# A change to a kernel

A Trainium2 kernel in raw Bass for eight cores. Each change is traced through the code before it is run; then its result is given, and at the end why.

## The inputs

From the reference program:

~~~python
D_MODEL = 2048
BATCH = 4
SEQ = 4096
DEPTH = 1
PLE_DIM = 256
D_FF = 4 * D_MODEL
EPS = 1e-6
GLA_HEADS = 4
GLA_KEY_W = D_MODEL // 4
GLA_VAL_W = D_MODEL // 2
GLA_DK = GLA_KEY_W // GLA_HEADS
GLA_DV = GLA_VAL_W // GLA_HEADS
GATE_RANK = 16
GATE_TAU = 16.0
CHUNK = 64
SB_W = D_MODEL // 2
SB_DH = 128
SB_HEADS = SB_W // SB_DH
SB_BLOCK = 128
IN_SPLITS = (GLA_KEY_W, GLA_KEY_W, GLA_VAL_W, GATE_RANK, GLA_VAL_W,
             SB_W, SB_W, SB_W, D_MODEL, D_MODEL)
IN_W = sum(IN_SPLITS)
kernel_name = "hybrid_gla_stickbreaking_gated_block"
def setup_inputs(seed: int = 0) -> dict:
    key = jax.random.key(seed)
    ks = jax.random.split(key, 20)
    def w(k, shape, fan_in):
        return jax.random.normal(k, shape, jnp.float32) * (fan_in ** -0.5)
    def gain(k, n):
        return 1.0 + 0.02 * jax.random.normal(k, (DEPTH, n), jnp.float32)
    return {
        "x": jax.random.normal(ks[0], (BATCH, SEQ, D_MODEL), jnp.float32),
        "p": jax.random.normal(ks[1], (DEPTH, BATCH, SEQ, PLE_DIM), jnp.float32),
        "norm_mix_pre": gain(ks[2], D_MODEL),
        "norm_mix_post": gain(ks[3], D_MODEL),
        "w_in": w(ks[4], (DEPTH, D_MODEL, IN_W), D_MODEL),
        "w_gate_up": w(ks[5], (DEPTH, GATE_RANK, GLA_KEY_W), GATE_RANK),
        "b_gate": 0.1 * jax.random.normal(ks[6], (DEPTH, GLA_KEY_W), jnp.float32),
        "gla_norm": gain(ks[7], GLA_DV),
        "w_branch_gla": w(ks[8], (DEPTH, GLA_VAL_W, D_MODEL), GLA_VAL_W),
        "w_branch_sb": w(ks[9], (DEPTH, SB_W, D_MODEL), SB_W),
        "w_out": w(ks[10], (DEPTH, D_MODEL, D_MODEL), D_MODEL),
        "norm_mlp_pre": gain(ks[11], D_MODEL),
        "norm_mlp_post": gain(ks[12], D_MODEL),
        "w_mlp_up": w(ks[13], (DEPTH, D_MODEL, D_FF), D_MODEL),
        "w_mlp_down": w(ks[14], (DEPTH, D_FF, D_MODEL), D_FF),
        "norm_ple": gain(ks[15], D_MODEL),
        "w_ple_gate": w(ks[16], (DEPTH, D_MODEL, D_MODEL), D_MODEL),
        "w_ple_proj": w(ks[17], (DEPTH, PLE_DIM, D_MODEL), PLE_DIM),
    }
~~~

## The kernel

This version passes the check below. Parts that the changes do not touch are left out, as marked.

~~~python
import numpy as np
import concourse.bass as bass
import concourse.mybir as mybir
from concourse.bass_utils import run_bass_kernel_spmd
from contextlib import ExitStack
F32 = mybir.dt.float32
BF16 = mybir.dt.bfloat16
AF = mybir.ActivationFunctionType
ALU = mybir.AluOpType
EPS = 1e-6
SCALE = float(128 ** -0.5)
NSLOT = 5
NA = 24
G_PRE, G_POST, G_MPRE, G_MPOST, G_PLE, G_GLA = 0, 16, 32, 48, 64, 80
class Counts:
    def __init__(self, nc, es, known):
        self.nc, self.es, self.known = nc, es, known
        self.sem, self.value, self.event = {}, {}, {}
    def get(self, name):
        if name not in self.sem:
            self.sem[name] = self.es.enter_context(self.nc.semaphore(name))
            self.value[name] = 0
        return self.sem[name]
    def sig(self, name, *keys):
        s = self.get(name)
        self.value[name] += 1
        for k in keys:
            self.event[k] = (name, self.value[name])
        return s, 1
    def dma(self, name, *keys):
        s = self.get(name)
        self.value[name] += 16
        for k in keys:
            self.event[k] = (name, self.value[name])
        return s, 16
    def at(self, *key):
        if self.known is None:
            return None
        return self.known[key]
class Queue:
    def __init__(self, eng, counts):
        self.eng, self.counts, self.had = eng, counts, {}
    def wait_ge(self, event):
        if event is not None:
            name, value = event
            if self.had.get(name, 0) < value:
                self.had[name] = value
                self.eng.wait_ge(self.counts.get(name), value)
class Plan:
    def __init__(self):
        self.items = []
        self.bank, self.before, self.in_bank = {}, {}, {}
        self.panels, self.panel_no, self.panel_end = [], {}, {}
        self.banks, self.turn = (0, 1, 2), 0
        self.late, self.att, self.aux = [], [], []
        self.att_rate = self.att_due = self.aux_rate = self.aux_due = 0.0
    def take(self, tile, bank=None):
        if bank is None:
            bank = self.banks[self.turn % len(self.banks)]
            self.turn += 1
        self.bank[tile] = bank
        self.before[tile] = self.in_bank.get(bank)
        self.in_bank[bank] = tile
    def use_panel(self, key, tile):
        if key not in self.panel_no:
            self.panel_no[key] = len(self.panels)
            self.panels.append(key)
        self.panel_end[self.panel_no[key]] = tile
    def put_att(self):
        for it in self.att.pop(0):
            if it[0] == "z":
                self.take(("z", it[1], it[2]), 3 + it[2] % 2)
            elif it[0] == "av" and it[8]:
                self.take(("head", it[1], it[3]), 5 + it[3] % 2)
            self.items.append(it)
    def some_att(self, n):
        for _ in range(min(n, len(self.att))):
            self.put_att()
    def put_aux(self):
        self.items.append(self.aux.pop(0))
    def step(self):
        for e in self.late:
            e[0] -= 1
        due = [e[1] for e in self.late if e[0] <= 0]
        self.late = [e for e in self.late if e[0] > 0]
        self.items += due
        self.att_due = self.att_due + self.att_rate if self.att else 0.0
        while self.att and self.att_due >= 1:
            self.att_due -= 1
            self.put_att()
        self.aux_due = self.aux_due + self.aux_rate if self.aux else 0.0
        while self.aux and self.aux_due >= 1:
            self.aux_due -= 1
            self.put_aux()
    def flush(self):
        while self.late:
            self.items.append(self.late.pop(0)[1])
    def tile(self, tile, atoms, keys, late=0):
        self.take(tile)
        for n, k in enumerate(keys):
            self.use_panel(k, tile + ("half",) if len(keys) == 2 and n == 0 else tile)
        for a in range(atoms):
            self.items.append(("mm", tile, a, a == atoms - 1))
            if late and a == atoms - 1:
                self.late.append([late - 1, ("plus", tile)])
                self.late.append([late, ("late", tile)])
            self.step()
    def small(self, tile, bank=None):
        self.take(tile, bank)
        self.items.append(tile)
    def attend(self, J):
        steps, n_kv = [], 0
        for h in range(8):
            for Jk in range(J, -1, -1):
                for hb in (1, 0):
                    for m in (3, 2, 1, 0):
                        m8 = 4 * hb + m
                        diag = Jk == J
                        steps.append((h, n_kv, m, 128 * (m8 // 2) if diag else 0, diag and m % 2 == 1, diag and m8 == 7, Jk == 0 and m8 == 0))
                    n_kv += 1
        out = [[("z", J, 0) + steps[0]]]
        for i, s in enumerate(steps):
            out.append([("c", J, i) + s] + ([("z", J, i + 1) + steps[i + 1]] if i + 1 < len(steps) else []))
            out.append([("av", J, i) + s])
        return out
    def prep(self, T):
        return [("x", T, c) for c in range(16)]
    def sums(self, T):
        self.small(("x_sum", T))
        self.small(("x_col", T))
    def assign_slots(self):
        free = [(i, None) for i in range(NSLOT)]
        self.slot, self.slot_before, self.load_at = [], [], {}
# ... lines 134 to 136 left out
        def load(where):
            while free and len(self.slot) < len(self.panels):
                s, n = free.pop(0)
                self.load_at.setdefault(where, []).append(len(self.slot))
                self.slot.append(s)
                self.slot_before.append(n)
        load(-1)
        for where, it in enumerate(self.items):
# ... lines 145 to 158 left out
def halves(J):
    return [(h, Jk, hb) for h in range(8) for Jk in range(J, -1, -1) for hb in (1, 0)]
def make_plan():
    P = Plan()
    put = P.items.append
# ... lines 164 to 170 left out
        for c, it in enumerate(P.prep(0)):
# ... lines 172 to 177 left out
    def proj(J, t):
        own = t == 1
        first = (J, t) == (0, 0)
        if first:
            first_tile()
        else:
            P.sums(2 * J + t)
            P.tile(("glr", J, t), 4, [])
        if J >= 2 and not own:
            for h in range(8):
                P.tile(("sk", J, t, h), 4, [("sk", h // 2, J, t)])
        for half in range(2):
            for blk in range(4):
                if half or not first:
                    P.tile(("gv", J, t, half, blk), 4, [("gv", 2 * half, J, t), ("gv", 2 * half + 1, J, t)])
            if half == 0:
                for blk in range(4):
                    P.small(("gl", J, t, blk))
        if own:
            for c in range(8):
                P.tile(("go", J, t, c), 4, [("go", c // 2, J, t)], late=2)
        for g in range(2):
            for h in (2 * g, 2 * g + 1):
                P.small(("bt", J, t, h))
            for h in (2 * g, 2 * g + 1):
                P.tile(("gk", J, t, h), 4, [("gk", g, J, t)])
            if own:
                for h in (2 * g, 2 * g + 1):
                    P.tile(("gq", J, t, h), 4, [("gq", g, J, t)])
        for blk in range(4):
            P.small(("ktr", J, t, blk))
        gla = []
        if own:
            for b in range(4):
                gla += [[("kv", J, 2 * b)], [("sc", J, 2 * b + 1)], [("o", J, 2 * b + 1)], [("ss", J, 2 * b + 1), ("kv", J, 2 * b + 1)], [], []]
        def gla_step():
            for it in gla.pop(0) if gla else []:
                if it[0] in ("sc", "ss"):
                    P.take(it, 3)
                else:
                    for b2 in range(2):
                        P.take(it + (b2,), (4 if it[0] == "kv" else 6) + b2)
                put(it)
        for h in range(8):
            if J < 2 or own:
                P.tile(("sk", J, t, h), 4, [("sk", h // 2, J, t)])
                gla_step()
        for half in range(2):
            for blk in range(4):
                P.tile(("sv", J, t, half, blk), 4, [("sv", 2 * half, J, t), ("sv", 2 * half + 1, J, t)])
                gla_step()
        if own:
            for h in range(8):
                P.tile(("sq", J, t, h), 4, [("sq", h // 2, J, t)])
                gla_step()
            put(("gla_end", J))
    def norm_tiles(J, w, tile):
        def stats(b):
            put(("nr", J, w, b))
            put(("nf", J, w, b))
        def turn(b):
            for half in range(2):
                P.small(("nt", J, w, b, half))
        for b in range(4):
            tile(b)
            if b >= 2:
                turn(b - 2)
            stats(b)
        P.some_att(4)
        turn(2)
        P.some_att(4)
        turn(3)
    def norm_rest(J, w, n):
        if n < 4:
            put(("nq", J, w, n))
    def dense(J):
        put(("load_r", J))
        put(("load_g", J, 0, 0))
        put(("load_g", J, 0, 1))
        for fp in range(8):
            for nm in ("ga", "gb"):
                for c in (2 * fp, 2 * fp + 1):
                    P.tile((nm, J, c), 4, [(nm, fp, J, 0)], late=2)
            for nm in ("ya", "yb"):
                for c in (2 * fp, 2 * fp + 1):
                    P.tile((nm, J, c), 2, [("br", fp, J, 0)])
        put(("load_x", J))
        for fc in range(4):
            def out_tile(b):
                if b == 1 and 0 < fc < 3:
                    put(("load_g", J, 0, fc + 1))
                P.tile(("out", J, fc, b), 4, [("out", 2 * fc, J, 0), ("out", 2 * fc + 1, J, 0)])
# ... lines 270 to 274 left out
        for q in range(4):
# ... lines 276 to 278 left out
            for i in range(16):
                P.tile(("up", J, q, i), 4, [("up", 8 * q + i // 2, J, 0)])
# ... lines 281 to 285 left out
            for fc in range(4):
                def dn_tile(b):
# ... lines 288 to 290 left out
                    P.tile(("dn", J, q, fc, b), 4, [("dn", 8 * q + 2 * fc, J, 0), ("dn", 8 * q + 2 * fc + 1, J, 0)])
# ... lines 292 to 307 left out
            P.aux, P.aux_rate = P.prep(2 * J + 4), 0.27
        before = None
        for fc in range(4):
            for b in range(4):
                norm_rest(J, 1, 4 * fc + b)
                P.tile(("pg", J, fc, b), 4, [("pg", 2 * fc, J, 0), ("pg", 2 * fc + 1, J, 0)], late=2)
                if before:
# ... lines 315 to 321 left out
            P.put_aux()
    for J in range(4):
        if J != 1:
            P.aux, P.aux_rate = P.prep(2 * J + 1), 0.15
            proj(J, 0)
        else:
            P.aux, P.aux_rate = P.prep(3), 0.15
            P.att, P.att_rate, P.att_due = P.attend(0), 1.25, 0.0
            proj(1, 0)
            while P.att:
                P.put_att()
# ... lines 333 to 340 left out
            continue
        P.banks = (0, 1, 2, 7)
        P.att = P.attend(J)
        P.att_rate, P.att_due = len(P.att) / 800.0, 0.0
        put(("att_begin", J))
        dense(J - 1)
        while P.att:
            P.put_att()
        P.banks = (0, 1, 2)
    P.banks = (0, 1, 2, 7)
# ... lines 351 to 353 left out
def program(nc, es, counts):
    sig, at = counts.sig, counts.at
    plan = make_plan()
    def dram(name, shape, dt=F32, kind="ExternalInput"):
        return nc.dram_tensor(name, shape, dt, kind=kind).ap()
    xs = dram("xs", [8, 128, 8192])
# ... lines 360 to 377 left out
    def sb(name, shape, dt):
        return es.enter_context(nc.sbuf_tensor(name, shape, dt))
    ring = [sb("ring%d" % i, [128, 4096], BF16) for i in range(NSLOT)]
    xst = [sb("xst%d" % i, [128, 512], F32) for i in range(4)]
    rb = [sb("rb%d" % i, [128, 512], F32) for i in range(2)]
    acc = sb("acc", [128, 512], F32)
    sqt = sb("sqt", [128, 512], F32)
    H = sb("H", [128, 2048], F32)
# ... lines 386 to 391 left out
    gains = sb("gains_sb", [128, 96], F32)
# ... lines 393 to 404 left out
    def carve(a, kb, shape, dt):
        nbytes = int(np.prod(shape[1:])) * (4 if dt == F32 else 2)
        lo = int(kb * 1024)
        v = area[a][0:shape[0], lo // 2: (lo + nbytes) // 2]
        if dt == F32:
            v = v.bitcast(F32)
        if len(shape) == 3:
            v = v.rearrange("p (a b) -> p a b", a=shape[1])
        elif len(shape) == 4:
            v = v.rearrange("p (a b c) -> p a b c", a=shape[1], b=shape[2])
        return v
    S = ("S0", "S1")
# ... lines 417 to 420 left out
    gst = [[carve(s, 24 + 2 * i, [128, 512], F32) for i in range(4)] for s in S]
# ... lines 422 to 429 left out
    gv = [carve("B", 8 * t, [128, 4, 1024], BF16) for t in range(2)]
# ... lines 431 to 444 left out
    silu_g = carve("W", 0, [128, 8, 512], BF16)
# ... lines 446 to 452 left out
    Ab = [carve("W", 8 + i, [128, 512], BF16) for i in range(2)]
    Kt = [carve("W", 10 + 2 * i, [128, 2, 256], BF16) for i in range(3)]
    Vt = [carve("W", 11 + 2 * i, [128, 2, 2, 128], BF16) for i in range(3)]
    rbg = carve("B", 16, [128, 512], F32)
    ps = [es.enter_context(nc.psum_tensor("ps%d" % i, [128, 512], F32)) for i in range(8)]
    def bank(tile):
        return ps[plan.bank[tile]]
    def on_act(tile):
        return tile[-1] % 2 == 0
    def hs_of(J, wh, b):
        return hs1[b % 2] if wh == 0 else hs2[J % 2][b]
    def res_of(J, wh, b):
        return (xb if wh == 0 else h1b)[J % 2][b]
    def r_col(T, blk):
        return st[:, 80 + 4 * (T % 2) + blk:81 + 4 * (T % 2) + blk]
    def ff(fc):
        return slice(512 * fc, 512 * fc + 512)
    def u_of(J, t):
        return (uO if t else uN)[J % 2]
    def panel(key):
        return ring[plan.slot[plan.panel_no[key]]]
    def dma_wait_panel(key):
        return at("panel", plan.panel_no[key])
    def psum_free(tile):
        return at("free", plan.before[tile]) if plan.before[tile] is not None else None
    def rb_read(T):
        J, t = T // 2, T % 2
        ev = [at("free", ("sk", J, t, h)) for h in range(8)] + [at("free", ("sv", J, t, 1, blk)) for blk in range(4)]
        if t:
            ev += [at("r_out", J)] + [at("free", ("sq", J, t, h)) for h in range(8)]
        return ev
    def tensor_program():
        pe = Queue(nc.tensor, counts)
        mm = nc.tensor.matmul
        for it in plan.items:
            kind = it[0]
            if kind == "mm":
# ... lines 490 to 495 left out
                if stage in ("gv", "sv"):
                    t, half, blk = tile[2:]
                    U = u_of(J, t)
# ... lines 499 to 503 left out
                elif stage == "glr":
                    t = tile[2]
                    U = u_of(J, t)
# ... lines 507 to 510 left out
                elif stage in ("ya", "yb"):
                    c = tile[2]
                    n = 8
                    O = oaT[J % 2] if stage == "ya" else qob[J % 2]
# ... lines 515 to 539 left out
                else:
                    c = tile[-1]
                    if stage in ("gk", "gq", "go", "sk", "sq"):
                        R = u_of(J, tile[2])
                        key = (stage, c // 2, J, tile[2])
                        pe.wait_ge(at("u", 2 * J + tile[2], 4 * a + 3))
                    elif stage in ("ga", "gb"):
                        R = uO[J % 2]
                        key = (stage, c // 2, J, 0)
                    else:
                        R = u2
# ... lines 551 to 565 left out
            elif kind == "x_mm":
# ... lines 567 to 570 left out
                for tl in tiles:
                    if tl[0] == "glr":
                        inst = mm(bank(tl)[0:16, :], wglr[:, c * 16:(c + 1) * 16], uN[0][:, c, :], start=c == 0, stop=c == 15)
                    else:
                        blk = tl[4]
                        pe.wait_ge(dma_wait_panel(key))
                        inst = mm(bank(tl)[:], uN[0][:, c, blk * 128:(blk + 1) * 128], panel(key)[:, (c % 8) * 512:(c % 8 + 1) * 512], start=c == 0, stop=c == 15)
                if c == 15:
                    inst.then_inc(*sig("pe_tile", *[("tile", tl) for tl in tiles]))
            elif kind == "x_sum":
                T = it[1]
# ... lines 582 to 585 left out
            elif kind == "x_col":
                T = it[1]
# ... lines 588 to 702 left out
    def scalar_program():
        ac = Queue(nc.scalar, counts)
        act = nc.scalar.activation
        ac.wait_ge(at("gains"))
        squares = []
        def squares_free(*keys):
            for k in squares:
                ac.wait_ge(at(*k))
            squares[:] = keys
        for it in plan.items:
            kind = it[0]
            if kind == "x":
                T, c = it[1:]
                src = xst[c % 4][:]
                ac.wait_ge(at("x_in", T, c))
                if c == 0:
                    ac.wait_ge(at("tile", ("x_col", T - 1)) if T else None)
                    act(out=acc[:], in_=src, func=AF.Square).then_inc(*sig("act_x", ("x_sqd", T, c)))
                else:
                    squares_free(("x_acc", T, c))
                    act(out=sqt[:], in_=src, func=AF.Square).then_inc(*sig("act_x", ("x_sqd", T, c)))
            elif kind == "x_sum":
                T = it[1]
# ... lines 726 to 732 left out
            elif kind == "x_col":
                T = it[1]
# ... lines 735 to 737 left out
                ac.wait_ge(at("c_ln", T))
                act(out=rc, in_=rc, func=AF.Exp, scale=-0.5).then_inc(*sig("act_x", ("x_rc", T)))
            elif kind == "held" and it[1][0] == "gv":
                gv_out(ac, it[1])
            elif kind == "mm" and it[3]:
# ... lines 743 to 747 left out
                elif stage == "go":
                    c = tile[3]
                    ac.wait_ge(at("go_z", J, c))
                    act(out=o[:], in_=gst[J % 2][c % 4], func=AF.Exp, scale=-1.0).then_inc(*sig("act_out", ("sig_e", tile)))
                elif stage == "sv" and on_act(tile):
                    t, half, blk = tile[2:]
                    ac.wait_ge(at("tile", tile))
                    ac.wait_ge(at("qd", J, t, 3) if t else at("ki", J, t, 3))
                    ac.wait_ge(at("x_rc", 2 * J + t))
                    act(out=vst[:, half, blk, :], in_=o[:], func=AF.Copy, scale=r_col(2 * J + t, blk)).then_inc(*sig("act_out", ("free", tile)))
                elif stage in ("ga", "gb"):
                    c = tile[2]
                    i = 4 * (c // 2 % 2) + 2 * (stage == "gb") + c % 2
                    ac.wait_ge(at("free", tile))
                    act(out=sg[i], in_=sg[i], func=AF.Exp, scale=-1.0).then_inc(*sig("act_out", ("sig_e", tile)))
                elif stage == "out":
                    fc, b = tile[2:]
# ... lines 765 to 780 left out
                        act(out=mB[b][:, ff(fc)], in_=o[:], func=AF.Copy, scale=st[:, 36 + b:37 + b]).then_inc(*sig("act_out", ("free", tile)))
                    if q == 3:
                        ac.wait_ge(at("free", tile))
# ... lines 784 to 793 left out
                    act(out=pt[J % 2][n % 4], in_=o[:], func=AF.Exp, scale=st[:, 36 + b:37 + b]).then_inc(*sig("act_out", ("free", tile), ("sig_e", tile)))
# ... lines 795 to 812 left out
            elif kind == "nq":
# ... lines 814 to 816 left out
                for fc in range(4):
                    squares_free(("h_sq_c", J, wh, b, fc))
                    act(out=junk[:], in_=mB[b][:, ff(fc)], func=AF.Square, scale=2048 ** -0.5, accum_out=st[:, 16 + 4 * b + fc:17 + 4 * b + fc]).then_inc(
                        *sig("act_norm", ("h_sq_c", J, wh, b, fc), *([("h_sq", J, wh, b)] if fc == 3 else [])))
                ac.wait_ge(at("h_sq", J, wh, b))
# ... lines 822 to 824 left out
                ac.wait_ge(at("hms_ln", J, wh, b))
                act(out=st[:, 48 + b:49 + b] if wh else st[:, 36 + b:37 + b], in_=st[:, 44 + b:45 + b], func=AF.Exp, scale=-0.5 if wh else -1.0).then_inc(*sig("act_norm", ("hr", J, wh, b) if wh else ("r2", J, wh, b)))
            elif kind == "late":
                tile = it[1]
                stage, J = tile[:2]
                if stage == "go":
                    t_ = bank(tile)[:]
                elif stage == "pg":
                    t_ = pt[J % 2][tile[3]]
                else:
                    t_ = sg[4 * (tile[2] // 2 % 2) + 2 * (stage == "gb") + tile[2] % 2]
                ac.wait_ge(at("sig_1", tile))
                act(out=t_, in_=t_, func=AF.Ln).then_inc(*sig("act_out", ("sig_l", tile)))
                ac.wait_ge(at("sig_l", tile))
                act(out=t_, in_=t_, func=AF.Exp, scale=-1.0).then_inc(*sig("act_out", ("sig", tile)))
            elif kind == "gl":
                J, t, blk = it[1:]
# ... lines 842 to 893 left out
    def gv_out(ac, tile):
        J, t, half, blk = tile[1:]
        if on_act(tile):
            ac.wait_ge(at("tile", tile))
            ac.wait_ge(at("y_out", J - 2, t) if J >= 2 else None)
            ac.wait_ge(at("x_rc", 2 * J + t))
            nc.scalar.activation(out=gv[t][:, blk, half * 512:(half + 1) * 512], in_=bank(tile)[:], func=AF.Copy, scale=r_col(2 * J + t, blk)).then_inc(*sig("act_out", ("free", tile)))
    def vector_program():
        dv = Queue(nc.vector, counts)
        V = nc.vector
        stt, tt = V.scalar_tensor_tensor, V.tensor_tensor
# ... lines 905 to 909 left out
        def gv_out_v(tile):
            J, t, half, blk = tile[1:]
            if not on_act(tile):
                dv.wait_ge(at("tile", tile))
                dv.wait_ge(at("y_out", J - 2, t) if J >= 2 else None)
                dv.wait_ge(at("x_rc", 2 * J + t))
                V.tensor_scalar(out=gv[t][:, blk, half * 512:(half + 1) * 512], in0=bank(tile)[:], scalar1=r_col(2 * J + t, blk), scalar2=None, op0=ALU.mult).then_inc(*sig("dve_out", ("free", tile)))
        def glr_out(tile):
            J, t = tile[1:]
            dv.wait_ge(at("tile", tile))
            dv.wait_ge(at("glr_ones", J, t))
            dv.wait_ge(at("x_r", 2 * J + t))
            tt(out=glrT1[0:16, :], in0=bank(tile)[0:16, :], in1=rb[t][0:16, :], op=ALU.mult).then_inc(*sig("dve_out", ("free", tile), ("glr", J, t)))
        for it in plan.items:
            kind = it[0]
            if kind == "x":
                T, c = it[1:]
                J, t = T // 2, T % 2
                if c == 0 and J >= 2:
                    dv.wait_ge(at("fin", J - 2, 15) if t else at("hs", J - 2, 1, 1, 1))
                    dv.wait_ge(at("tile", ("pg", J - 2, 3, 3)) if t else None)
                dv.wait_ge(at("x_in", T, c))
                V.tensor_scalar(out=u_of(J, t)[:, c, :], in0=xst[c % 4][:], scalar1=gains[:, G_PRE + c:G_PRE + c + 1], scalar2=None, op0=ALU.mult).then_inc(*sig("dve_x", ("u", T, c)))
                if c:
                    dv.wait_ge(at("x_sqd", T, c))
                    dv.wait_ge(at("x_acc", T, c - 1) if c > 1 else None)
                    tt(out=acc[:], in0=acc[:], in1=sqt[:], op=ALU.add).then_inc(*sig("dve_x", ("x_acc", T, c)))
            elif kind == "x_mm" and it[1] == 0:
                V.memset(glrT1[:], 1.0).then_inc(*sig("dve_out", ("glr_ones", 0, 0)))
            elif kind == "held":
                if it[1][0] == "gv":
# ... lines 941 to 951 left out
            elif kind == "mm" and it[3]:
# ... lines 953 to 959 left out
                elif stage in ("ga", "gb"):
# ... lines 961 to 964 left out
                    dv.wait_ge(at("r_in", J))
                    dv.wait_ge(at("gla_end", J + 1) if J < 3 else None)
                    dv.wait_ge(at("y", J, c - 4) if c >= 4 else None)
                    dv.wait_ge(at("y_out", J - 1, i // 4) if J else None)
                    tt(out=t_, in0=o[:], in1=rbg, op=ALU.mult).then_inc(*sig("dve_out", ("free", tile)))
                elif stage == "go":
                    c = tile[3]
                    dv.wait_ge(at("tile", tile))
                    dv.wait_ge(at("x_r", 2 * J + 1))
                    dv.wait_ge(at("silu", J, c - 4) if c >= 4 else None)
                    tt(out=gst[J % 2][c % 4], in0=o[:], in1=rb[1][:], op=ALU.mult).then_inc(*sig("dve_out", ("go_z", J, c)))
                elif stage == "gk":
                    t, h = tile[2:]
                    dv.wait_ge(at("tile", tile))
                    dv.wait_ge(at("enb", J, t, h))
                    dv.wait_ge(at("x_r", 2 * J + t))
                    tt(out=enb[h % 2], in0=enb[h % 2], in1=rb[t][:], op=ALU.mult).then_inc(*sig("dve_out", ("enbr", J, t, h)))
                    dv.wait_ge(at("enbr", J, t, h))
                    if t:
                        dv.wait_ge(at("tile", ("ktr", J, 0, 3)))
                    else:
                        dv.wait_ge(at("y_out", J - 2, 3) if J >= 2 else None)
                    tt(out=kiT[:, h, :], in0=o[:], in1=enb[h % 2], op=ALU.mult).then_inc(*sig("dve_out", ("free", tile), ("ki", J, t, h)))
                elif stage == "gq":
# ... lines 989 to 993 left out
                    stt(out=qdT[:, h, :], in0=o[:], scalar=SCALE, in1=eb[h % 2], op0=ALU.mult, op1=ALU.mult).then_inc(*sig("dve_out", ("free", tile), ("qd", J, t, h)))
# ... lines 995 to 1003 left out
                    tt(out=kst[:, h, :], in0=o[:], in1=rb[t][:], op=ALU.mult).then_inc(*sig("dve_out", ("free", tile)))
# ... lines 1005 to 1008 left out
                    V.tensor_scalar(out=vst[:, half, blk, :], in0=o[:], scalar1=r_col(2 * J + t, blk), scalar2=None, op0=ALU.mult).then_inc(*sig("dve_out", ("free", tile)))
# ... lines 1010 to 1013 left out
                    stt(out=qob[J % 2][:, h, :], in0=o[:], scalar=SCALE, in1=rb[1][:], op0=ALU.mult, op1=ALU.mult).then_inc(*sig("dve_out", ("free", tile), ("q", J, h)))
# ... lines 1015 to 1020 left out
                    tt(out=t_, in0=o[:], in1=t_, op=ALU.mult).then_inc(*sig("dve_out", ("free", tile)))
# ... lines 1022 to 1028 left out
                    tt(out=mB[b][:, ff(fc)], in0=o[:], in1=Gb[fc % 2][:], op=ALU.mult).then_inc(*sig("dve_out", ("free", tile), ("mg", J, 0, fc, b)))
# ... lines 1030 to 1034 left out
                    V.tensor_scalar(out=rt[i % 4], in0=o[:], scalar1=0.0, scalar2=None, op0=ALU.max).then_inc(*sig("dve_out", ("free", tile), ("rt", J, q, i)))
                elif stage == "dn":
                    q, fc, b = tile[2:]
                    if q or not on_act(tile):
# ... lines 1039 to 1044 left out
                        else:
                            dv.wait_ge(at("free", ("dn", J, q - 1, fc, b)))
                            inst = stt(out=mB[b][:, ff(fc)], in0=o[:], scalar=r2, in1=mB[b][:, ff(fc)], op0=ALU.mult, op1=ALU.add)
                        inst.then_inc(*sig("dve_out", ("free", tile)))
            elif kind == "plus":
                tile = it[1]
                stage, J = tile[:2]
                if stage == "go":
                    t_ = bank(tile)[:]
                elif stage == "pg":
                    t_ = pt[J % 2][tile[3]]
                else:
                    t_ = sg[4 * (tile[2] // 2 % 2) + 2 * (stage == "gb") + tile[2] % 2]
                dv.wait_ge(at("sig_e", tile))
                V.tensor_scalar(out=t_, in0=t_, scalar1=1e18, scalar2=1.0, op0=ALU.min, op1=ALU.add).then_inc(*sig("dve_out", ("sig_1", tile)))
            elif kind == "fg":
                J, fc, b = it[1:]
                dv.wait_ge(at("m_sq", J, 1, fc, b))
                dv.wait_ge(at("gain_in", J, 1, fc))
                tt(out=mB[b][:, ff(fc)], in0=mB[b][:, ff(fc)], in1=Gb[fc % 2][:], op=ALU.mult).then_inc(*sig("dve_norm", ("mg", J, 1, fc, b)))
            elif kind == "nt":
                J, wh, b, half = it[1:]
# ... lines 1067 to 1086 left out
            elif kind == "nq" and it[2]:
                J, wh, b = it[1:]
                dv.wait_ge(at("hr", J, wh, b))
                V.tensor_scalar(out=st[:, 36 + b:37 + b], in0=st[:, 48 + b:49 + b], scalar1=-1.0, scalar2=None, op0=ALU.mult).then_inc(*sig("dve_norm", ("r2", J, wh, b)))
            elif kind == "late" and it[1][0] == "go":
                tile = it[1]
                J, c = tile[1], tile[3]
                dv.wait_ge(at("sig", tile))
                dv.wait_ge(at("att_end", J - 1) if J else None)
                tt(out=silu_g[:, c, :], in0=bank(tile)[:], in1=gst[J % 2][c % 4], op=ALU.mult).then_inc(*sig("dve_out", ("free", tile), ("silu", J, c)))
            elif kind == "ktr":
                J, t, blk = it[1:]
                dv.wait_ge(at("tile", it))
                dv.wait_ge(at("y_out", J - 2, 2) if J >= 2 else None)
                V.tensor_copy(out=ktok[t][:, blk, :], in_=bank(it)[:].bitcast(BF16)[:, 0:512]).then_inc(*sig("dve_out", ("free", it), ("ktok", J, t, blk)))
            elif kind == "sc":
                J, m = it[1:]
# ... lines 1104 to 1137 left out
            elif kind == "gla_end":
                J = it[1]
# ... lines 1140 to 1167 left out
    def gpsimd_program():
        po = Queue(nc.gpsimd, counts)
        for b, lo in ((idb, 0), (negM, 128), (negUb, 256)):
            nc.gpsimd.dma_start(out=b[:], in_=consts_d[:, lo:lo + 128]).then_inc(*counts.dma("const_in", ("consts",)))
        nc.gpsimd.dma_start(out=wglr[:], in_=w_glr).then_inc(*counts.dma("const_in", ("consts",)))
        def load(n):
            name, i = plan.panels[n][:2]
            if plan.slot_before[n] is not None:
                po.wait_ge(at("tile", plan.panel_end[plan.slot_before[n]]))
            src = w_pp if name == "pp" else w[name][i]
            nc.gpsimd.dma_start(out=ring[plan.slot[n]][:], in_=src).then_inc(*counts.dma("panel_in%d" % plan.slot[n], ("panel", n)))
        for n in plan.load_at[-1]:
            load(n)
        for where, it in enumerate(plan.items):
            kind = it[0]
            if kind == "mm" and it[3]:
                tile = it[1]
                if tile[0] == "yb":
                    J, c = tile[1:]
                    i = 4 * (c // 2 % 2) + c % 2
                    po.wait_ge(at("free", tile))
                    po.wait_ge(at("v_out", J + 1, 1) if J < 3 else None)
                    po.wait_ge(at("k_out", J + 1, 1) if J < 3 else None)
                    po.wait_ge(at("tile", ("pg", J - 1, 3, 3)) if J else None)
                    nc.gpsimd.tensor_tensor(out=yT[:, c, :], in0=sg[i], in1=sg[i + 2], op=ALU.add).then_inc(*sig("pool_sum", ("y", J, c)))
            elif kind == "load_p":
                J = it[1]
                po.wait_ge(at("mg", J, 1, 2, 3))
                nc.gpsimd.dma_start(out=pT, in_=pp[J]).then_inc(*counts.dma("pT_in", ("pT", J)))
            for n in plan.load_at.get(where, ()):
                load(n)
    def sync_program():
        sy = Queue(nc.sync, counts)
        nc.sync.dma_start(out=xst[0][:], in_=xs[0, :, 0:512]).then_inc(*counts.dma("x_in0", ("x_in", 0, 0)))
        nc.sync.dma_start(out=gains[:], in_=gains_d).then_inc(*counts.dma("small_in", ("gains",)))
        for c in range(1, 4):
            nc.sync.dma_start(out=xst[c][:], in_=xs[0, :, c * 512:(c + 1) * 512]).then_inc(*counts.dma("x_in%d" % c, ("x_in", 0, c)))
        nc.sync.dma_start(out=triN[:], in_=consts_d[:, 384:512]).then_inc(*counts.dma("tri_in"))
        nc.sync.dma_start(out=maskC[:], in_=consts_d[:, 512:640]).then_inc(*counts.dma("tri_in", ("tri",)))
        def x_load(n):
            T, c = divmod(n, 16)
            if n >= 4:
                sy.wait_ge(at("u", (n - 4) // 16, (n - 4) % 16))
                sy.wait_ge(at("x_sqd", (n - 4) // 16, (n - 4) % 16))
            nc.sync.dma_start(out=xst[c % 4][:], in_=xs[T, :, c * 512:(c + 1) * 512]).then_inc(*counts.dma("x_in%d" % (c % 4), ("x_in", T, c)))
        def kv_load(J, n):
            h, Jk, hb = halves(J)[n]
            if n >= 3:
                sy.wait_ge(at("avd", J, 4 * (n - 3) + 3))
            sy.wait_ge(at("k_out", J, 1))
            sy.wait_ge(at("v_out", J, 1))
            nc.sync.dma_start(out=Kt[n % 3], in_=kcache[Jk, h, :, hb, :, :]).then_inc(*counts.dma("kv_in%d" % (n % 3)))
            nc.sync.dma_start(out=Vt[n % 3], in_=vcache[Jk, h, :, hb, :, :, :]).then_inc(*counts.dma("kv_in%d" % (n % 3), ("kv_load", J, n)))
        nc.sync.dma_start(out=wg1sb[:], in_=wg1).then_inc(*counts.dma("wg1_in", ("wg1", 0, 0)))
        for it in plan.items:
            kind = it[0]
            if kind == "x":
                n = 16 * it[1] + it[2] + 4
                if n < 128:
                    x_load(n)
            elif kind == "x_sum" and it[1] % 2:
                J = it[1] // 2
                sy.wait_ge(at("x_r", it[1]))
                nc.sync.dma_start(out=rd[J:J + 1, :], in_=rb[1][0:1, :]).then_inc(*counts.dma("r_stored", ("r_out", J)))
            elif kind == "load_r":
                J = it[1]
                sy.wait_ge(at("r_out", J))
                sy.wait_ge(at("gla_end", J + 1) if J < 3 else None)
                sy.wait_ge(at("y_out", J - 1, 2) if J else None)
                nc.sync.dma_start(out=rbg, in_=rd[J:J + 1, :].to_broadcast([128, 512])).then_inc(*counts.dma("r_in", ("r_in", J)))
            elif kind == "mm" and it[2] == 0 and it[1][0] == "glr":
                J, t = it[1][1:]
                if t:
                    sy.wait_ge(at("v_out", J, 0))
                elif J:
                    sy.wait_ge(at("v_out", J - 1, 1))
                    sy.wait_ge(at("tile", ("pg", J - 2, 3, 3)) if J >= 2 else None)
                    sy.wait_ge(at("nf", J - 2, 1, 3) if J >= 2 else None)
                nc.sync.dma_start(out=wg1sb[:], in_=wg1).then_inc(*counts.dma("wg1_in", ("wg1", J, t)))
            elif kind == "mm" and it[3] and it[1][0] == "sk":
                J, t, h = it[1][1:]
# ... lines 1249 to 1255 left out
            elif kind == "z" and it[2] == 0:
                J = it[1]
# ... lines 1258 to 1265 left out
            elif kind == "load_x":
                J = it[1]
# ... lines 1268 to 1303 left out
def build():
    known = None
    for _ in range(2):
        nc = bass.Bass("TRN2", target_bir_lowering=False)
        with ExitStack() as es:
            counts = Counts(nc, es, known)
            program(nc, es, counts)
        known = counts.event
    return nc
def _fm(W):
    K, N = W.shape
    return np.ascontiguousarray(W.reshape(K // 128, 128, N // 256, 256).transpose(2, 1, 0, 3).reshape(N // 256, 128, (K // 128) * 256))
def _tm(W):
    K, N = W.shape
    return np.ascontiguousarray(W.reshape(2, 8, 128, N // 512, 512).transpose(3, 0, 2, 1, 4).reshape(2 * (N // 512), 128, 4096))
# ... lines 1319 to 1338 left out
    gains = np.zeros((128, 96), np.float32)
# ... lines 1340 to 1354 left out
def _tokens(xb, c):
    blocks = xb.reshape(32, 128, -1)
    if c == 0:
        blocks = np.concatenate([np.zeros_like(blocks[:1]), blocks[:31]], 0)
    return blocks.reshape(4, 4, 2, 128, -1)
def _featmajor(t):
    return t.T.reshape(-1, 128, 512).transpose(1, 0, 2).reshape(128, -1)
def prep_core(inp, b, c):
    x = np.asarray(inp["x"], dtype=np.float32)
    p = np.asarray(inp["p"], dtype=np.float32)
    xb = _tokens(x[b], c)
    pb = _tokens(p[0, b], c)
    xs = np.stack([_featmajor(xb[j, :, t].reshape(512, 2048)) for j in range(4) for t in range(2)], 0)
    pp = np.stack([_featmajor(pb[j, :, 1].reshape(512, 256)) for j in range(4)], 0)
    xo = xb[:, :, 1].transpose(0, 2, 1, 3).reshape(4, 128, 8192)
    return {"xo": np.ascontiguousarray(xo), "xs": np.ascontiguousarray(xs), "pp": np.ascontiguousarray(pp)}
_CACHE = {}
# ... lines 1372 to 1391 left out
~~~

## The check

Each version is built for the chip and then run in the instruction-level simulator with its race detector on. The run must end, and the outputs must be finite and agree with the reference within bounds. A version can fail by a data race, a semaphore race, a deadlock, NaN or inf, wrong values, a read of memory that it has not written, or a refusal by the build. The simulator fills memory that was never written with NaN and refuses most reads of bytes that still belong to an earlier tile.

## Change 1, to the kernel above

~~~diff
--- before.py
+++ after.py
@@ -54,6 +54,7 @@
         self.banks, self.turn = (0, 1, 2), 0
         self.late, self.att, self.aux = [], [], []
         self.att_rate = self.att_due = self.aux_rate = self.aux_due = 0.0
+        self.att_wait = 0
     def take(self, tile, bank=None):
         if bank is None:
             bank = self.banks[self.turn % len(self.banks)]
@@ -73,9 +74,6 @@
             elif it[0] == "av" and it[8]:
                 self.take(("head", it[1], it[3]), 5 + it[3] % 2)
             self.items.append(it)
-    def some_att(self, n):
-        for _ in range(min(n, len(self.att))):
-            self.put_att()
     def put_aux(self):
         self.items.append(self.aux.pop(0))
     def step(self):
@@ -84,7 +82,10 @@
         due = [e[1] for e in self.late if e[0] <= 0]
         self.late = [e for e in self.late if e[0] > 0]
         self.items += due
-        self.att_due = self.att_due + self.att_rate if self.att else 0.0
+        if self.att_wait:
+            self.att_wait -= 1
+        elif self.att:
+            self.att_due += self.att_rate
         while self.att and self.att_due >= 1:
             self.att_due -= 1
             self.put_att()
@@ -240,18 +241,18 @@
                 P.small(("nt", J, w, b, half))
         for b in range(4):
             tile(b)
+            if b == 0:
+                rate, P.att_rate = P.att_rate, 0.0
             if b >= 2:
                 turn(b - 2)
             stats(b)
-        P.some_att(4)
         turn(2)
-        P.some_att(4)
         turn(3)
+        P.att_rate = rate
     def norm_rest(J, w, n):
         if n < 4:
             put(("nq", J, w, n))
     def dense(J):
-        put(("load_r", J))
         put(("load_g", J, 0, 0))
         put(("load_g", J, 0, 1))
         for fp in range(8):
@@ -308,6 +309,8 @@
             P.aux, P.aux_rate = P.prep(2 * J + 4), 0.27
         before = None
         for fc in range(4):
+            if fc == 1 and J < 3:
+                put(("load_r", J + 1))
             for b in range(4):
                 norm_rest(J, 1, 4 * fc + b)
                 P.tile(("pg", J, fc, b), 4, [("pg", 2 * fc, J, 0), ("pg", 2 * fc + 1, J, 0)], late=2)
@@ -322,11 +325,12 @@
             P.put_aux()
     for J in range(4):
         if J != 1:
-            P.aux, P.aux_rate = P.prep(2 * J + 1), 0.15
+            P.aux, P.aux_rate = P.prep(2 * J + 1), 0.19
             proj(J, 0)
         else:
-            P.aux, P.aux_rate = P.prep(3), 0.15
-            P.att, P.att_rate, P.att_due = P.attend(0), 1.25, 0.0
+            put(("load_r", 0))
+            P.aux, P.aux_rate = P.prep(3), 0.18
+            P.att, P.att_rate, P.att_due, P.att_wait = P.attend(0), 1.25, 0.0, 8
             proj(1, 0)
             while P.att:
                 P.put_att()
@@ -341,7 +345,7 @@
             continue
         P.banks = (0, 1, 2, 7)
         P.att = P.attend(J)
-        P.att_rate, P.att_due = len(P.att) / 800.0, 0.0
+        P.att_rate, P.att_due, P.att_wait = len(P.att) / 755.0, 0.0, 12
         put(("att_begin", J))
         dense(J - 1)
         while P.att:
@@ -453,7 +457,9 @@
     Ab = [carve("W", 8 + i, [128, 512], BF16) for i in range(2)]
     Kt = [carve("W", 10 + 2 * i, [128, 2, 256], BF16) for i in range(3)]
     Vt = [carve("W", 11 + 2 * i, [128, 2, 2, 128], BF16) for i in range(3)]
-    rbg = carve("B", 16, [128, 512], F32)
+    x0 = [carve("B", 2 * c, [128, 512], F32) for c in range(16)]
+    rbg = H[:, 1536:2048]
+    ge = [H[:, 512 * i:512 * i + 512] for i in range(3)]
     ps = [es.enter_context(nc.psum_tensor("ps%d" % i, [128, 512], F32)) for i in range(8)]
     def bank(tile):
         return ps[plan.bank[tile]]
@@ -463,6 +469,8 @@
         return hs1[b % 2] if wh == 0 else hs2[J % 2][b]
     def res_of(J, wh, b):
         return (xb if wh == 0 else h1b)[J % 2][b]
+    def x_src(T, c):
+        return xst[c % 4][:] if T else x0[c]
     def r_col(T, blk):
         return st[:, 80 + 4 * (T % 2) + blk:81 + 4 * (T % 2) + blk]
     def ff(fc):
@@ -573,7 +581,7 @@
                         inst = mm(bank(tl)[0:16, :], wglr[:, c * 16:(c + 1) * 16], uN[0][:, c, :], start=c == 0, stop=c == 15)
                     else:
                         blk = tl[4]
-                        pe.wait_ge(dma_wait_panel(key))
+                        pe.wait_ge(at("part", plan.panel_no[key], c % 8 // 2))
                         inst = mm(bank(tl)[:], uN[0][:, c, blk * 128:(blk + 1) * 128], panel(key)[:, (c % 8) * 512:(c % 8 + 1) * 512], start=c == 0, stop=c == 15)
                 if c == 15:
                     inst.then_inc(*sig("pe_tile", *[("tile", tl) for tl in tiles]))
@@ -713,7 +721,7 @@
             kind = it[0]
             if kind == "x":
                 T, c = it[1:]
-                src = xst[c % 4][:]
+                src = x_src(T, c)
                 ac.wait_ge(at("x_in", T, c))
                 if c == 0:
                     ac.wait_ge(at("tile", ("x_col", T - 1)) if T else None)
@@ -748,7 +756,8 @@
                 elif stage == "go":
                     c = tile[3]
                     ac.wait_ge(at("go_z", J, c))
-                    act(out=o[:], in_=gst[J % 2][c % 4], func=AF.Exp, scale=-1.0).then_inc(*sig("act_out", ("sig_e", tile)))
+                    ac.wait_ge(at("silu", J, c - 3) if c >= 3 else at("hs", J - 2, 1, 2, 1) if J >= 2 else None)
+                    act(out=ge[c % 3], in_=gst[J % 2][c % 4], func=AF.Exp, scale=-1.0).then_inc(*sig("act_out", ("sig_e", tile)))
                 elif stage == "sv" and on_act(tile):
                     t, half, blk = tile[2:]
                     ac.wait_ge(at("tile", tile))
@@ -828,7 +837,7 @@
                 tile = it[1]
                 stage, J = tile[:2]
                 if stage == "go":
-                    t_ = bank(tile)[:]
+                    t_ = ge[tile[3] % 3]
                 elif stage == "pg":
                     t_ = pt[J % 2][tile[3]]
                 else:
@@ -929,7 +938,7 @@
                     dv.wait_ge(at("fin", J - 2, 15) if t else at("hs", J - 2, 1, 1, 1))
                     dv.wait_ge(at("tile", ("pg", J - 2, 3, 3)) if t else None)
                 dv.wait_ge(at("x_in", T, c))
-                V.tensor_scalar(out=u_of(J, t)[:, c, :], in0=xst[c % 4][:], scalar1=gains[:, G_PRE + c:G_PRE + c + 1], scalar2=None, op0=ALU.mult).then_inc(*sig("dve_x", ("u", T, c)))
+                V.tensor_scalar(out=u_of(J, t)[:, c, :], in0=x_src(T, c), scalar1=gains[:, G_PRE + c:G_PRE + c + 1], scalar2=None, op0=ALU.mult).then_inc(*sig("dve_x", ("u", T, c)))
                 if c:
                     dv.wait_ge(at("x_sqd", T, c))
                     dv.wait_ge(at("x_acc", T, c - 1) if c > 1 else None)
@@ -972,7 +981,7 @@
                     dv.wait_ge(at("tile", tile))
                     dv.wait_ge(at("x_r", 2 * J + 1))
                     dv.wait_ge(at("silu", J, c - 4) if c >= 4 else None)
-                    tt(out=gst[J % 2][c % 4], in0=o[:], in1=rb[1][:], op=ALU.mult).then_inc(*sig("dve_out", ("go_z", J, c)))
+                    tt(out=gst[J % 2][c % 4], in0=o[:], in1=rb[1][:], op=ALU.mult).then_inc(*sig("dve_out", ("go_z", J, c), ("free", tile)))
                 elif stage == "gk":
                     t, h = tile[2:]
                     dv.wait_ge(at("tile", tile))
@@ -1050,7 +1059,7 @@
                 tile = it[1]
                 stage, J = tile[:2]
                 if stage == "go":
-                    t_ = bank(tile)[:]
+                    t_ = ge[tile[3] % 3]
                 elif stage == "pg":
                     t_ = pt[J % 2][tile[3]]
                 else:
@@ -1093,7 +1102,7 @@
                 J, c = tile[1], tile[3]
                 dv.wait_ge(at("sig", tile))
                 dv.wait_ge(at("att_end", J - 1) if J else None)
-                tt(out=silu_g[:, c, :], in0=bank(tile)[:], in1=gst[J % 2][c % 4], op=ALU.mult).then_inc(*sig("dve_out", ("free", tile), ("silu", J, c)))
+                tt(out=silu_g[:, c, :], in0=ge[c % 3], in1=gst[J % 2][c % 4], op=ALU.mult).then_inc(*sig("dve_out", ("silu", J, c)))
             elif kind == "ktr":
                 J, t, blk = it[1:]
                 dv.wait_ge(at("tile", it))
@@ -1176,8 +1185,10 @@
                 po.wait_ge(at("tile", plan.panel_end[plan.slot_before[n]]))
             src = w_pp if name == "pp" else w[name][i]
             nc.gpsimd.dma_start(out=ring[plan.slot[n]][:], in_=src).then_inc(*counts.dma("panel_in%d" % plan.slot[n], ("panel", n)))
-        for n in plan.load_at[-1]:
-            load(n)
+        for i in range(4):
+            for n in range(2):
+                nc.gpsimd.dma_start(out=ring[plan.slot[n]][:, 1024 * i:1024 * i + 1024], in_=w["gv"][n][:, 1024 * i:1024 * i + 1024]).then_inc(
+                    *counts.dma("panel_in%d" % plan.slot[n], ("part", n, i), *([("panel", n)] if i == 3 else [])))
         for where, it in enumerate(plan.items):
             kind = it[0]
             if kind == "mm" and it[3]:
@@ -1194,19 +1205,22 @@
                 J = it[1]
                 po.wait_ge(at("mg", J, 1, 2, 3))
                 nc.gpsimd.dma_start(out=pT, in_=pp[J]).then_inc(*counts.dma("pT_in", ("pT", J)))
+            elif kind == "x" and it[1] == 0 and it[2] in (9, 11, 13):
+                po.wait_ge(at("u", 0, it[2] - 4))
+                load(plan.load_at[-1][it[2] // 2 - 2])
             for n in plan.load_at.get(where, ()):
                 load(n)
     def sync_program():
         sy = Queue(nc.sync, counts)
-        nc.sync.dma_start(out=xst[0][:], in_=xs[0, :, 0:512]).then_inc(*counts.dma("x_in0", ("x_in", 0, 0)))
+        nc.sync.dma_start(out=x0[0], in_=xs[0, :, 0:512]).then_inc(*counts.dma("x0_in0", ("x_in", 0, 0)))
         nc.sync.dma_start(out=gains[:], in_=gains_d).then_inc(*counts.dma("small_in", ("gains",)))
-        for c in range(1, 4):
-            nc.sync.dma_start(out=xst[c][:], in_=xs[0, :, c * 512:(c + 1) * 512]).then_inc(*counts.dma("x_in%d" % c, ("x_in", 0, c)))
+        for c in range(1, 16):
+            nc.sync.dma_start(out=x0[c], in_=xs[0, :, c * 512:(c + 1) * 512]).then_inc(*counts.dma("x0_in%d" % c, ("x_in", 0, c)))
         nc.sync.dma_start(out=triN[:], in_=consts_d[:, 384:512]).then_inc(*counts.dma("tri_in"))
         nc.sync.dma_start(out=maskC[:], in_=consts_d[:, 512:640]).then_inc(*counts.dma("tri_in", ("tri",)))
         def x_load(n):
             T, c = divmod(n, 16)
-            if n >= 4:
+            if n >= 20:
                 sy.wait_ge(at("u", (n - 4) // 16, (n - 4) % 16))
                 sy.wait_ge(at("x_sqd", (n - 4) // 16, (n - 4) % 16))
             nc.sync.dma_start(out=xst[c % 4][:], in_=xs[T, :, c * 512:(c + 1) * 512]).then_inc(*counts.dma("x_in%d" % (c % 4), ("x_in", T, c)))
@@ -1223,7 +1237,7 @@
             kind = it[0]
             if kind == "x":
                 n = 16 * it[1] + it[2] + 4
-                if n < 128:
+                if 16 <= n < 128:
                     x_load(n)
             elif kind == "x_sum" and it[1] % 2:
                 J = it[1] // 2
@@ -1232,8 +1246,7 @@
             elif kind == "load_r":
                 J = it[1]
                 sy.wait_ge(at("r_out", J))
-                sy.wait_ge(at("gla_end", J + 1) if J < 3 else None)
-                sy.wait_ge(at("y_out", J - 1, 2) if J else None)
+                sy.wait_ge(at("hs", J - 1, 1, 2, 1) if J else None)
                 nc.sync.dma_start(out=rbg, in_=rd[J:J + 1, :].to_broadcast([128, 512])).then_inc(*counts.dma("r_in", ("r_in", J)))
             elif kind == "mm" and it[2] == 0 and it[1][0] == "glr":
                 J, t = it[1][1:]
~~~

### Trace

1. The diff, hunk by hunk.
- Plan: `att_wait` is new, `some_att` is removed, and `step` holds attention back for `att_wait` steps.
- `norm_tiles`: `att_rate` is zero between the first tile and the end.
- `load_r` moves from the head of `dense(J)` to `fc == 1` of pg in `dense(J-1)`, or before `proj(1, 0)` for J=0. Rates change to 0.19, 0.18 and /755.
- Buffers: `x0` is 16 pieces of 2 KiB in area B; `rbg` moves from B to `H[:, 1536:2048]`; `ge` is three pieces of `H[:, 0:1536]`.
- PE: `x_mm` waits on `("part", panel, c % 8 // 2)`.
- ACT and DVE: tile 0 is read from `x0`; the go sigmoid moves from its PSUM bank to `ge`; the bank's `free` moves to `go_z`.
- Pool: panels 0 and 1 are loaded in four quarters each, on `panel_in<slot>`; the other three initial panels load at x 9, 11, 13.
- Sync: 16 `x0` loads on 16 semaphores `x0_in0..15`; `x_load` starts at n=16; `load_r` has new waits.

2. Plan arithmetic. Does `rate` exist when restored? It is set at b=0 of the same call. Steps in one dense: ga/gb 128, ya/yb 64, out 64, up 256, dn 256, pg 64, 832 in all. About 24 frozen steps and 12 waiting leave about 796, above 755, and `while P.att` empties the rest. A hidden call of the removed `some_att` cannot be excluded from the print (dense is partly left out); the two printed calls are gone.

3. `x0` bytes. `carve("B", 2 * c, ...)` spans 0 to 32 KiB of B, where `gv[t]` holds 0 to 16. Could gv be written while x0 is still read? `gv_out` waits `tile` and `x_rc` of tile 0. The x_rc chain runs behind the sums over `acc`, and each addition waits `x_sqd`; ACT's square of x0[15] is therefore done. DVE's own reads come earlier in its FIFO, and PE needed u from all of them. The remaining residents of B are left out, but the printed kiT and ktok writes follow gk and ktr tiles of tile 0, later still. The size of B is not printed.

4. `x0` semaphores. Each piece has its own name, `x0_in%d`, with one increment of 16, so the wait for 16 has one meaning. For T=1, n=16..19 write xst for the first time with no reader before; n=20 waits u and x_sqd of n=16. The `16 <= n` test starts at x item c=12. These close.

5. go through `ge`. DVE writes gst (`go_z`) and frees the bank; after that no go instruction touches the bank, since plus, late and silu all use `ge[c % 3]`. For c=0 in J=0 H is untouched. For c=3, ACT waits `silu(J, 0)`, DVE's last read of ge[0]; c=7 waits silu 4. Can this wait on itself? late=2 emits plus right after tile c and late one step on, during tile c+1, so silu c-3 is already earlier in DVE's queue. The operands are fp32 SBUF on 128 partitions, legal for both engines.

6. H after a norm. ge at J>=2 and `load_r` at J>=1 wait `hs(.., 1, 2, 1)`, not block 3. Is H still in use for block 3? The order puts `stats(3)` (nr, nf) before `turn(2)`. The lines that use H are left out, so this is left unjudged. Columns 1536 up do not meet ge. rbg(J+1) loads after ga/gb of J, whose reads precede the norm. `r_out(J+1)` is stored in proj(J+1), before dense(J).

7. Late panel loads: c=9, 11, 13 give `load_at[-1]` indices 2, 3, 4, each into an unused slot after u 5, 7, 9. That covers five slots. The content of `assign_slots` is partly left out, but NSLOT is 5.

8. The quarters of panels 0 and 1. The loop is `for i in range(4): for n in range(2):` with `*counts.dma("panel_in%d" % plan.slot[n], ("part", n, i), ...)`. For the slot of panel 0 the four DMAs raise one semaphore and record events 16, 32, 48, 64. No wait stands between them: Pool issues all eight back to back.
PE waits `at("part", plan.panel_no[key], c % 8 // 2)`: c=0 and 1 need 16, c=2 needs 32, c=6 needs 64. Columns match: quarter i is 1024 wide, two chunks of 512.

9. What does the wait for 16 prove? The Trainium skill's DMA page says that a DMA's increment is up to 16 separate +1 writes from independent engines, that DMAs on one queue do not complete in FIFO order, and that of two in flight on one semaphore an intermediate wait can pass before the earlier one has landed. Eight engines may have finished quarters 0 and 1 while the others have finished neither: the count is 16 and part of quarter 0 is missing.
Is there another order? u(0, c) comes from DVE and x0 loads, which say nothing of the panel. Pool's first wait is `at("u", 0, 5)` at x item 9, after all eight. Nothing separates the quarters.

10. Was this shape already in the passing code? `const_in`, `tri_in` and `kv_in` share a semaphore among DMAs, but their recorded event is the final total (64, 32, and the pair's sum), which needs every increment. `panel_in` formerly had one DMA per slot, reused only after the prior panel's end tile. The intermediate waits at 16, 32 and 48 are new; only 64 is sound.

11. Weighing. Steps 3 to 5 close on printed waits; step 6 rests on unseen lines. Step 9 is met at the first `x_mm` of gv, c=0: a wait at 16 on a count that increments from quarters 0 to 3 can meet. A race detector should be expected to report that wait as a semaphore race before any wrong value shows. The doubt is whether the simulator treats DMAs of one issuing queue as completing in order. The forecast is a semaphore race on `panel_in`.

Verdict before the run: it fails with a semaphore race (chance of passing: 23 in 100).

### Result

The version failed with a semaphore race.

~~~text
SemaphoreRace: PE (I-46) waits for semaphore $102 panel_in0 >= 16, which can be met by Pool (I-43837) (incremented it to 16) and also by Pool (I-43843) (incremented it to 64): on hardware the wait may pass after either.
~~~

## Trying a fix

Step 9 already found this fault. PE's wait for `panel_in0` >= 16 is the `("part", 0, 0)` wait of the first gv `x_mm`. Pool's I-43837 and I-43843 raise the count to 16 and to 64, so they are quarters 0 and 3 of panel 0. Each quarter needs its own count.

~~~diff
--- before.py
+++ after.py
@@ -1189,5 +1189,5 @@
             for n in range(2):
                 nc.gpsimd.dma_start(out=ring[plan.slot[n]][:, 1024 * i:1024 * i + 1024], in_=w["gv"][n][:, 1024 * i:1024 * i + 1024]).then_inc(
-                    *counts.dma("panel_in%d" % plan.slot[n], ("part", n, i), *([("panel", n)] if i == 3 else [])))
+                    *counts.dma("part_in%d_%d" % (n, i), ("part", n, i), *([("panel", n)] if i == 3 else [])))
         for where, it in enumerate(plan.items):
             kind = it[0]
~~~

Each quarter now has one DMA on its own semaphore, so 16 means that quarter landed. PE waits for all four before a panel ends, and the slot's next load waits for that end; `panel_in0` and `panel_in1` start clean, since the quarters no longer raise them. Eight more semaphores should fit. The remaining risks are a left-out early reader of `("panel", n)`, which marks only quarter 3, and the reuse of `H` from step 6. A pass is likely. Chance of passing: 82 in 100.

The patched version passed the check.

The run confirms that the shared count was the fault the check met, in the simulator; the patched version was not run on a chip. The patch cures it: one DMA and one increment of 16 per quarter, with the overlap kept, for eight more semaphores. It leaves `("panel", n)` of panels 0 and 1 marking quarter 3 alone, which the forecast says. The printed reader, `x_mm`, waits for parts instead. The hunks on `H` and `x0` were not tested alone.

## Why change 1 failed

The rule that decides the case comes from the Trainium skill's DMA page: a semaphore shared by DMAs in flight shows that a given one has landed only at the total of them all. Before the change each slot had one DMA in flight: PE waited for the whole panel, and the slot's next load waited for the end tile of the panel before it.

A chip could be harmed too: that page reports stale partitions on trn2, in one test program, from this sharing; no run on a chip of this kernel is shown.

The trace in hindsight. The forecast was right, and steps 8 to 10 decided it and hold. Step 11's doubt, whether the simulator takes DMAs of one queue as completing in order, is settled: the detector does not. Steps 2 and 6 rested on left-out lines (dense, the `hs` and `H` users), step 7 partly on `assign_slots`, and step 3 partly on the size and other residents of area `B`, so step 11 goes too far where it says that step 3 closes on printed waits; the patched version leaves those hunks unchanged and passes, which settles them for the simulator only. The trace named no second fault, and the run showed none.

To carry over. When one DMA is split so that consumers can start on its parts, check whether the parts share a semaphore while in flight: a wait for less than the total of all of them does not show that a given part has landed.
